# Moving the Strassen weight-quarter sums of the MLP from the vector engine to GpSimd, with the vector schedule adjusted around them

A Trainium2 kernel in raw Bass, reviewed for correctness before it was run.

## The reference

~~~python
import jax, jax.numpy as jnp
from jax import lax
import numpy as np
D_MODEL = 1024
BATCH = 1
SEQ = 128
DEPTH = 2
DEC_BATCH = 1
DEC_SEQ = 512
PAST_LEN = 128
GRID_W = 64
HEAD_DIM = 64
NA_HEADS = 4
NA_WIN_ROWS = 8
NA_WIN_COLS = 16
NA_QCOLS = 16
NA_KCOLS = 32
POOL_GROUPS = 4
POOL_GW = 64
POOL_WINDOWS = (2, 4, 8, 16)
MLA_HEADS = 4
MLA_Q_RANK = 256
MLA_KV_RANK = 128
MLA_NOPE = 64
MLA_ROPE = 32
MLA_V = 64
SWA_HEADS = 4
SWA_KV_HEADS = 2
SWA_WINDOW = 128
SWA_BLOCK = 128
D_FF = 4 * D_MODEL
Q_BLOCK = 128
ROPE_THETA = 10000.0
EPS = 1e-6
NEG = -1e30
IN_SIZES = (NA_HEADS * HEAD_DIM, NA_HEADS * HEAD_DIM, NA_HEADS * HEAD_DIM,
            POOL_GROUPS * POOL_GW,
            MLA_Q_RANK, MLA_KV_RANK, MLA_ROPE,
            SWA_HEADS * HEAD_DIM, SWA_KV_HEADS * HEAD_DIM, SWA_KV_HEADS * HEAD_DIM)
IN_COLS = sum(IN_SIZES)
MIX_WIDTH = NA_HEADS * HEAD_DIM + POOL_GROUPS * POOL_GW + MLA_HEADS * MLA_V + SWA_HEADS * HEAD_DIM
kernel_name = 'hybrid_dit_parallel_heads_step'
def rms_norm(x, g):
    xf = x.astype(jnp.float32)
    xf = xf * lax.rsqrt(jnp.mean(xf * xf, axis=-1, keepdims=True) + EPS)
    return (xf * g.astype(jnp.float32)).astype(x.dtype)
def adaln(cond, w, b):
    return jnp.split(jax.nn.silu(cond) @ w + b, 6, axis=-1)
def axial_rope(x, rows, cols):
    half = x.shape[-1] // 2
    quarter = half // 2
    freqs = ROPE_THETA ** (-jnp.arange(quarter, dtype=jnp.float32) / quarter)
    def rotate(xa, pos):
        ang = pos.astype(jnp.float32)[:, None] * freqs
        cos = jnp.cos(ang)[:, None, :]
        sin = jnp.sin(ang)[:, None, :]
        x1, x2 = xa[..., :quarter], xa[..., quarter:]
        return jnp.concatenate([x1 * cos - x2 * sin, x1 * sin + x2 * cos], axis=-1)
    xf = x.astype(jnp.float32)
    out = jnp.concatenate([rotate(xf[..., :half], rows), rotate(xf[..., half:], cols)], axis=-1)
    return out.astype(x.dtype)
def rope_tail(x, start, rows, cols):
    return jnp.concatenate([x[..., :start], axial_rope(x[..., start:], rows, cols)], axis=-1)
def dense_attention(q, k, v, sink=None):
    b, nq, h, dk = q.shape
    scale = dk ** -0.5
    qb = q.reshape(b, nq // Q_BLOCK, Q_BLOCK, h, dk).swapaxes(0, 1)
    def block(qi):
        s = jnp.einsum('bqhd,bkhd->bhqk', qi, k).astype(jnp.float32) * scale
        if sink is not None:
            s_sink = jnp.broadcast_to(sink.astype(jnp.float32)[None, :, None, None], s.shape[:-1] + (1,))
            p = jax.nn.softmax(jnp.concatenate([s, s_sink], axis=-1), axis=-1)[..., :-1]
        else:
            p = jax.nn.softmax(s, axis=-1)
        return jnp.einsum('bhqk,bkhd->bqhd', p.astype(v.dtype), v)
    out = lax.map(block, qb)
    return out.swapaxes(0, 1).reshape(b, nq, h, v.shape[-1])
def neighbourhood_attention(q, k, v, ctx_k, ctx_v, rpb):
    b, n, h, d = q.shape
    rows = n // GRID_W
    wr = min(NA_WIN_ROWS, rows)
    ncb = GRID_W // NA_QCOLS
    qr = jnp.arange(rows)
    key_rows = jnp.clip(qr - wr // 2, 0, rows - wr)[:, None] + jnp.arange(wr)[None, :]
    qcol = jnp.arange(GRID_W).reshape(ncb, NA_QCOLS)
    col_start = jnp.clip(qcol - NA_WIN_COLS // 2, 0, GRID_W - NA_WIN_COLS)
    key_cols = jnp.clip(col_start[:, :1], 0, GRID_W - NA_KCOLS) + jnp.arange(NA_KCOLS)[None, :]
    nk = wr * NA_KCOLS
    def gather(x):
        xg = x.reshape(b, rows, GRID_W, h, d)
        blk = xg[:, key_rows[:, None, :, None], key_cols[None, :, None, :]]
        return blk.reshape(b, rows, ncb, nk, h, d)
    kb, vb = gather(k), gather(v)
    qg = q.reshape(b, rows, ncb, NA_QCOLS, h, d)
    inside = (key_cols[:, None, :] >= col_start[:, :, None]) & (key_cols[:, None, :] < col_start[:, :, None] + NA_WIN_COLS)
    mask = jnp.broadcast_to(inside[:, :, None, :], (ncb, NA_QCOLS, wr, NA_KCOLS)).reshape(ncb, NA_QCOLS, nk)
    dr = key_rows - qr[:, None] + NA_WIN_ROWS - 1
    dc = jnp.clip(key_cols[:, None, :] - qcol[:, :, None] + NA_WIN_COLS - 1, 0, 2 * NA_WIN_COLS - 2)
    bias = rpb[:, dr[:, None, None, :, None], dc[None, :, :, None, :]]
    bias = bias.transpose(1, 2, 0, 3, 4, 5).reshape(rows, ncb, h, NA_QCOLS, nk).astype(jnp.float32)
    scale = d ** -0.5
    s_loc = jnp.einsum('brcqhd,brckhd->brchqk', qg, kb).astype(jnp.float32) * scale + bias
    s_loc = jnp.where(mask[None, None, :, None, :, :], s_loc, NEG)
    s_ctx = jnp.einsum('brcqhd,blhd->brchql', qg, ctx_k).astype(jnp.float32) * scale
    p = jax.nn.softmax(jnp.concatenate([s_loc, s_ctx], axis=-1), axis=-1).astype(v.dtype)
    out = (jnp.einsum('brchqk,brckhd->brcqhd', p[..., :nk], vb)
           + jnp.einsum('brchql,blhd->brcqhd', p[..., nk:], ctx_v))
    return out.reshape(b, n, h, d)
def window_attention(q, k, v, ctx_k, ctx_v, sink):
    b, n, hq, d = q.shape
    nb = n // SWA_BLOCK
    g = hq // SWA_KV_HEADS
    qb = q.reshape(b, nb, SWA_BLOCK, SWA_KV_HEADS, g, d)
    def band(x):
        xp = jnp.pad(x, ((0, 0), (SWA_BLOCK, SWA_BLOCK), (0, 0), (0, 0)))
        xp = xp.reshape(b, nb + 2, SWA_BLOCK, SWA_KV_HEADS, d)
        return jnp.concatenate([xp[:, :nb], xp[:, 1:nb + 1], xp[:, 2:]], axis=2)
    kb, vb = band(k), band(v)
    kl = 3 * SWA_BLOCK
    qpos = jnp.arange(n).reshape(nb, SWA_BLOCK)
    kpos = (jnp.arange(nb)[:, None] - 1) * SWA_BLOCK + jnp.arange(kl)[None, :]
    valid = ((kpos[:, None, :] >= 0) & (kpos[:, None, :] < n)
             & (jnp.abs(kpos[:, None, :] - qpos[:, :, None]) <= SWA_WINDOW))
    scale = d ** -0.5
    s_loc = jnp.einsum('bnqhgd,bnjhd->bnhgqj', qb, kb).astype(jnp.float32) * scale
    s_loc = jnp.where(valid[None, :, None, None, :, :], s_loc, NEG)
    s_ctx = jnp.einsum('bnqhgd,blhd->bnhgql', qb, ctx_k).astype(jnp.float32) * scale
    s_sink = jnp.broadcast_to(sink.astype(jnp.float32).reshape(SWA_KV_HEADS, g)[None, None, :, :, None, None],
                              s_loc.shape[:-1] + (1,))
    p = jax.nn.softmax(jnp.concatenate([s_loc, s_ctx, s_sink], axis=-1), axis=-1).astype(v.dtype)
    out = (jnp.einsum('bnhgqj,bnjhd->bnqhgd', p[..., :kl], vb)
           + jnp.einsum('bnhgql,blhd->bnqhgd', p[..., kl:-1], ctx_v))
    return out.reshape(b, n, hq, d)
def multiscale_pool(x, w_pool, scale):
    b, n, _ = x.shape
    xf = x.astype(jnp.float32)
    t = jnp.arange(n)
    outs = []
    for gi, w in enumerate(POOL_WINDOWS):
        xg = xf[..., gi * POOL_GW:(gi + 1) * POOL_GW]
        cs = jnp.pad(jnp.cumsum(xg, axis=1), ((0, 0), (1, 0), (0, 0)))
        lo = jnp.clip(t - w // 2, 0, n)
        hi = jnp.clip(t - w // 2 + w, 0, n)
        mean = (cs[:, hi] - cs[:, lo]) / (hi - lo).astype(jnp.float32)[None, :, None]
        outs.append(mean - xg)
    pooled = jnp.stack(outs, axis=2).astype(x.dtype)
    y = jnp.einsum('bngc,gce->bnge', pooled, w_pool).reshape(b, n, POOL_GROUPS * POOL_GW)
    return y * scale
def project_mixers(h, p):
    b, n, _ = h.shape
    offs = np.cumsum(IN_SIZES)[:-1].tolist()
    (na_q, na_k, na_v, pool_in, mla_cq, mla_ckv, mla_kpe,
     swa_q, swa_k, swa_v) = jnp.split(h @ p['w_in'], offs, axis=-1)
    heads = lambda z, nh: z.reshape(b, n, nh, -1)
    na = (rms_norm(heads(na_q, NA_HEADS), p['na_q_norm']),
          rms_norm(heads(na_k, NA_HEADS), p['na_k_norm']),
          heads(na_v, NA_HEADS))
    mla_q = rms_norm(heads(rms_norm(mla_cq, p['mla_q_a_norm']) @ p['mla_w_uq'], MLA_HEADS), p['mla_q_norm'])
    ckv = rms_norm(mla_ckv, p['mla_kv_norm'])
    swa = (rms_norm(heads(swa_q, SWA_HEADS), p['swa_q_norm']),
           rms_norm(heads(swa_k, SWA_KV_HEADS), p['swa_k_norm']),
           heads(swa_v, SWA_KV_HEADS))
    return na, pool_in, mla_q, ckv, mla_kpe, swa
def mla_expand_kv(ckv, kpe, p):
    b, n, _ = ckv.shape
    kv = (ckv @ p['mla_w_ukv']).reshape(b, n, MLA_HEADS, MLA_NOPE + MLA_V)
    k_pe = jnp.broadcast_to(kpe[:, :, None, :], (b, n, MLA_HEADS, MLA_ROPE))
    k = rms_norm(jnp.concatenate([kv[..., :MLA_NOPE], k_pe], axis=-1), p['mla_k_norm'])
    return k, kv[..., MLA_NOPE:]
def channel_mlp(x, shift, scale, gate, p):
    h = rms_norm(x, p['norm2']) * (1 + scale) + shift
    z = jax.nn.relu(h @ p['mlp_w1'])
    return x + gate * ((z * z) @ p['mlp_w2'])
def context_layer(x, mod, p):
    sh1, sc1, g1, sh2, sc2, g2 = mod
    h = rms_norm(x, p['norm1']) * (1 + sc1) + sh1
    b, n, _ = h.shape
    (na_q, na_k, na_v), pool_in, mla_q, ckv, kpe, (sq, sk, sv) = project_mixers(h, p)
    o_na = dense_attention(na_q, na_k, na_v)
    o_pool = multiscale_pool(pool_in, p['pool_w'], p['pool_scale'])
    mk, mv = mla_expand_kv(ckv, kpe, p)
    o_mla = dense_attention(mla_q, mk, mv)
    rep = SWA_HEADS // SWA_KV_HEADS
    o_swa = dense_attention(sq, jnp.repeat(sk, rep, axis=2), jnp.repeat(sv, rep, axis=2), sink=p['swa_sink'])
    mixed = jnp.concatenate([o_na.reshape(b, n, -1), o_pool, o_mla.reshape(b, n, -1), o_swa.reshape(b, n, -1)], axis=-1)
    x = x + g1 * (mixed @ p['w_out'])
    return channel_mlp(x, sh2, sc2, g2, p), (na_k, na_v, ckv, kpe, sk, sv)
def latent_layer(x, mod, cache, rows, cols, p):
    sh1, sc1, g1, sh2, sc2, g2 = mod
    c_na_k, c_na_v, c_ckv, c_kpe, c_swa_k, c_swa_v = cache
    h = rms_norm(x, p['norm1']) * (1 + sc1) + sh1
    b, n, _ = h.shape
    (na_q, na_k, na_v), pool_in, mla_q, ckv, kpe, (sq, sk, sv) = project_mixers(h, p)
    o_na = neighbourhood_attention(na_q, na_k, na_v, c_na_k, c_na_v, p['na_rpb'])
    o_pool = multiscale_pool(pool_in, p['pool_w'], p['pool_scale'])
    mk, mv = mla_expand_kv(ckv, kpe, p)
    ck, cv = mla_expand_kv(c_ckv, c_kpe, p)
    q = rope_tail(mla_q, MLA_NOPE, rows, cols)
    mk = rope_tail(mk, MLA_NOPE, rows, cols)
    o_mla = dense_attention(q, jnp.concatenate([mk, ck], axis=1), jnp.concatenate([mv, cv], axis=1))
    o_swa = window_attention(axial_rope(sq, rows, cols), axial_rope(sk, rows, cols), sv, c_swa_k, c_swa_v, p['swa_sink'])
    mixed = jnp.concatenate([o_na.reshape(b, n, -1), o_pool, o_mla.reshape(b, n, -1), o_swa.reshape(b, n, -1)], axis=-1)
    x = x + g1 * (mixed @ p['w_out'])
    return channel_mlp(x, sh2, sc2, g2, p)
def setup_inputs(seed: int = 0) -> dict:
    key = jax.random.key(seed)
    keys = jax.random.split(key, 40)
    ki = iter(range(40))
    def normal(shape, scale):
        return jax.random.normal(keys[next(ki)], shape, jnp.float32) * scale
    def gain(shape):
        return 1.0 + normal(shape, 0.05)
    d = D_MODEL
    return {
        'x_prompt': normal((BATCH, SEQ, d), 1.0),
        'x_sample': normal((DEC_BATCH, DEC_SEQ, d), 1.0),
        'cache_na_k': normal((DEC_BATCH, DEPTH, PAST_LEN, NA_HEADS, HEAD_DIM), 1.0),
        'cache_na_v': normal((DEC_BATCH, DEPTH, PAST_LEN, NA_HEADS, HEAD_DIM), 1.0),
        'cache_mla_ckv': normal((DEC_BATCH, DEPTH, PAST_LEN, MLA_KV_RANK), 1.0),
        'cache_mla_kpe': normal((DEC_BATCH, DEPTH, PAST_LEN, MLA_ROPE), 1.0),
        'cache_swa_k': normal((DEC_BATCH, DEPTH, PAST_LEN, SWA_KV_HEADS, HEAD_DIM), 1.0),
        'cache_swa_v': normal((DEC_BATCH, DEPTH, PAST_LEN, SWA_KV_HEADS, HEAD_DIM), 1.0),
        'c': normal((DEC_BATCH, d), 1.0),
        'c_ctx': normal((d,), 1.0),
        'norm1': gain((DEPTH, d)),
        'norm2': gain((DEPTH, d)),
        'w_ada': normal((DEPTH, d, 6 * d), 0.5 * d ** -0.5),
        'b_ada': normal((DEPTH, 6 * d), 0.02),
        'w_in': normal((DEPTH, d, IN_COLS), d ** -0.5),
        'w_out': normal((DEPTH, MIX_WIDTH, d), MIX_WIDTH ** -0.5),
        'na_q_norm': gain((DEPTH, HEAD_DIM)),
        'na_k_norm': gain((DEPTH, HEAD_DIM)),
        'na_rpb': normal((DEPTH, NA_HEADS, 2 * NA_WIN_ROWS - 1, 2 * NA_WIN_COLS - 1), 0.5),
        'pool_w': normal((DEPTH, POOL_GROUPS, POOL_GW, POOL_GW), POOL_GW ** -0.5),
        'pool_scale': gain((DEPTH, POOL_GROUPS * POOL_GW)),
        'mla_q_a_norm': gain((DEPTH, MLA_Q_RANK)),
        'mla_w_uq': normal((DEPTH, MLA_Q_RANK, MLA_HEADS * (MLA_NOPE + MLA_ROPE)), MLA_Q_RANK ** -0.5),
        'mla_kv_norm': gain((DEPTH, MLA_KV_RANK)),
        'mla_w_ukv': normal((DEPTH, MLA_KV_RANK, MLA_HEADS * (MLA_NOPE + MLA_V)), MLA_KV_RANK ** -0.5),
        'mla_q_norm': gain((DEPTH, MLA_NOPE + MLA_ROPE)),
        'mla_k_norm': gain((DEPTH, MLA_NOPE + MLA_ROPE)),
        'swa_q_norm': gain((DEPTH, HEAD_DIM)),
        'swa_k_norm': gain((DEPTH, HEAD_DIM)),
        'swa_sink': normal((DEPTH, SWA_HEADS), 1.0),
        'mlp_w1': normal((DEPTH, d, D_FF), d ** -0.5),
        'mlp_w2': normal((DEPTH, D_FF, d), D_FF ** -0.5),
    }
def reference(x_prompt, x_sample, cache_na_k, cache_na_v, cache_mla_ckv, cache_mla_kpe, cache_swa_k, cache_swa_v,
              c, c_ctx, norm1, norm2, w_ada, b_ada, w_in, w_out, na_q_norm, na_k_norm, na_rpb, pool_w, pool_scale,
              mla_q_a_norm, mla_w_uq, mla_kv_norm, mla_w_ukv, mla_q_norm, mla_k_norm, swa_q_norm, swa_k_norm,
              swa_sink, mlp_w1, mlp_w2):
    n_lat = x_sample.shape[1]
    t = jnp.arange(n_lat, dtype=jnp.int32)
    rows, cols = t // GRID_W, t % GRID_W
    xp, xs = x_prompt, x_sample
    st_na_k, st_na_v, st_ckv, st_kpe, st_swa_k, st_swa_v = [], [], [], [], [], []
    for l in range(DEPTH):
        p = {
            'norm1': norm1[l], 'norm2': norm2[l], 'w_in': w_in[l], 'w_out': w_out[l],
            'na_q_norm': na_q_norm[l], 'na_k_norm': na_k_norm[l], 'na_rpb': na_rpb[l],
            'pool_w': pool_w[l], 'pool_scale': pool_scale[l],
            'mla_q_a_norm': mla_q_a_norm[l], 'mla_w_uq': mla_w_uq[l], 'mla_kv_norm': mla_kv_norm[l],
            'mla_w_ukv': mla_w_ukv[l], 'mla_q_norm': mla_q_norm[l], 'mla_k_norm': mla_k_norm[l],
            'swa_q_norm': swa_q_norm[l], 'swa_k_norm': swa_k_norm[l], 'swa_sink': swa_sink[l],
            'mlp_w1': mlp_w1[l], 'mlp_w2': mlp_w2[l],
        }
        mod_ctx = adaln(c_ctx, w_ada[l], b_ada[l])
        xp, (k_na, v_na, ckv, kpe, k_swa, v_swa) = context_layer(xp, mod_ctx, p)
        st_na_k.append(k_na)
        st_na_v.append(v_na)
        st_ckv.append(ckv)
        st_kpe.append(kpe)
        st_swa_k.append(k_swa)
        st_swa_v.append(v_swa)
        mod_lat = adaln(c[:, None, :], w_ada[l], b_ada[l])
        cache_l = (cache_na_k[:, l], cache_na_v[:, l], cache_mla_ckv[:, l], cache_mla_kpe[:, l],
                   cache_swa_k[:, l], cache_swa_v[:, l])
        xs = latent_layer(xs, mod_lat, cache_l, rows, cols, p)
    na_k_new = jnp.stack(st_na_k, axis=1)
    na_v_new = jnp.stack(st_na_v, axis=1)
    mla_ckv_new = jnp.stack(st_ckv, axis=1)
    mla_kpe_new = jnp.stack(st_kpe, axis=1)
    swa_k_new = jnp.stack(st_swa_k, axis=1)
    swa_v_new = jnp.stack(st_swa_v, axis=1)
    return (xp, xs, na_k_new, na_v_new, mla_ckv_new, mla_kpe_new, swa_k_new, swa_v_new)
_drawn_inputs = setup_inputs
def setup_inputs(seed=0):
    import zlib
    import numpy as np
    out = dict(_drawn_inputs(seed))
    spreads = {}
    factors = {'cache_na_k': 5.052,
     'cache_na_v': 4.02,
     'cache_mla_ckv': 8.0,
     'cache_mla_kpe': 8.0,
     'cache_swa_k': 6.552,
     'cache_swa_v': 5.232,
     'na_q_norm': 8.0,
     'na_rpb': 7.365,
     'pool_scale': 6.432,
     'mla_q_a_norm': 8.0,
     'mla_q_norm': 8.0,
     'mla_k_norm': 8.0,
     'swa_q_norm': 8.0,
     'swa_sink': 64.0}
    for name, (base, spread) in spreads.items():
        noise = np.random.default_rng([zlib.crc32(name.encode()), seed]).standard_normal(out[name].shape)
        drawn = base * np.exp(spread * noise) if base else spread * noise
        out[name] = __import__('jax').numpy.asarray(drawn.astype(out[name].dtype))
    for name, factor in factors.items():
        out[name] = (out[name] * factor).astype(out[name].dtype)
    return out
~~~

## The kernel before

This version passed the check below.

Parts that the change does not touch are left out, as marked.

~~~python
from contextlib import ExitStack
import numpy as np
import concourse.bass as bass
from concourse import mybir
ALU = mybir.AluOpType
ACT = mybir.ActivationFunctionType
AX_X = mybir.AxisListType.X
F32 = mybir.dt.float32
F32R = mybir.dt.float32r
P = 128
D = 1024
KC = D // P
DEPTH = 2
CTX, LAT, PAST = 128, 512, 128
NTOK = CTX + LAT
NT = NTOK // P
HALF = NTOK // 2
WIDE = CTX + LAT // 2
GRID_W = 64
ROWS = LAT // GRID_W
HD = 64
D_FF = 4 * D
EPS = 1e-6
NEG = -1e30
THETA = 10000.0
POOL_WINDOWS = (2, 4, 8, 16)
PAD = 8
SEG = CTX + LAT + 4 * PAD
KV_RANK, Q_RANK, NOPE, ROPE, DV = 128, 256, 64, 32, 64
QK = NOPE + ROPE
SCALE = HD ** -0.5
SCALE_C = QK ** -0.5
COLS = {"naq": 0, "nak": 256, "nav": 512, "pool": 768, "cq": 1024, "ckv": 1280, "swq": 1440, "swkv": 1696}
KPE = 1408
UW = 256
WU = KC * UW
CKV_W = 160
GROUPS = 8
GC = D_FF // P // GROUPS
AR, AC = 4, 256
ADA_GROUPS = (2, 0, 3, 1)
OWN, OVER_MIX, FIRST, ROOM = 2, 2, 6, 10
AFTER_X = OWN + OVER_MIX + FIRST
# ... lines 44 to 55 left out
CQ_BANKS = (4, 5, 0, 6, 7)
NCB, QC, KCOLS = 4, 16, 32
KEY_START = [min(max(min(max(QC * b - 8, 0), GRID_W - 16), 0), GRID_W - KCOLS) for b in range(NCB)]
R_ADA, R_N1, R_N2, R_PS, R_C, NVEC = 0, 48, 56, 64, 66, 82
SHIFT1, SCALE1, GATE1, SHIFT2, SCALE2, GATE2 = (8 * i for i in range(6))
H_DVE = (0, 1, 4, 6)
GAINS = {"na_q_norm": 64, "na_k_norm": 64, "swa_q_norm": 64, "swa_k_norm": 64, "mla_q_a_norm": 256,
         "mla_q_norm": 96, "mla_k_norm": 96, "mla_kv_norm": 128, "swa_sink": 4}
GAIN_AT = dict(zip(GAINS, np.cumsum([0, *GAINS.values()])[:-1].tolist()))
NGAIN = sum(GAINS.values())
# ... lines 66 to 75 left out
BW = 512
NBLK = {"w1": 7, "w2": 4}
MLP0, MLP_UNITS = 13, 32
W1_PER_LAYER = 2 * GROUPS
PLAIN = 2
SEVEN = W1_PER_LAYER - PLAIN
RING0 = MLP0 + PLAIN
RING_PAD_AT, RING_PAD = MLP0 + MLP_UNITS - 2, 6
W1_ORDER = ("11", "s2", "s1", "s3", "12", "22", "s4")
X_ORDER = ("b11", "b21", "t1", "t4", "t2", "t3", "b22")
X_MADE = ("b11", "b12", "t1", "b21", "b22", "t2", "t3", "t4")
XW = NTOK // 2 + 2
# ... lines 88 to 124 left out
def hybrid_kernel(nc, a, o):
# ... lines 126 to 189 left out
    XM = 4 * XW
# ... lines 191 to 241 left out
    H_HI, H_LO = KC * NTOK, 2 * KC * NTOK
# ... lines 243 to 249 left out
    with ctx:
        ps = ctx.enter_context(nc.psum_tensor("ps", [P, 4096], F32))
        rpb_pad = nc.dram_tensor("rpb_pad", (DEPTH, 60, 64), F32).ap()
        nav_rows = nc.dram_tensor("nav_rows", (DEPTH, LAT, 256), F32).ap()
        def sem(name):
            return ctx.enter_context(nc.semaphore(name))
# ... lines 256 to 322 left out
        def blocks_of(n):
            return 1 if is_plain(n) else NBLK.get(units[n][1], 1)
        def splits(n, b=None):
            return sum(blocks_of(m) for m in range(n)) + (blocks_of(n) if b is None else b + 1)
        def ring_index(n, b):
# ... lines 328 to 333 left out
        def block_source(n, b):
# ... lines 335 to 340 left out
            return quarter(n, name)
        def quarter(n, name):
            v = w_raw[:, n % 2, :].rearrange("p (k c) -> p k c", k=KC)
            r, k = int(name[0]) - 1, int(name[1]) - 1
# ... lines 345 to 375 left out
        def wait_unit_done(eng, n):
            u = units[n]
            l, kind = u[0], u[1]
            if kind in ("w1", "w2"):
                g, j = u[2], u[3]
                if kind == "w1":
                    eng.wait_ge(plain_done, 2 * PLAIN * l + 2 * j + 2)
                else:
                    eng.wait_ge(y_done, (l * GROUPS + g) * KC + 4 * j + 4)
# ... lines 385 to 392 left out
        NORMS = ("cq", "ckv", "q", "k", "naq", "nak", "swq", "swkv")
# ... lines 394 to 451 left out
        IN_ATTENTION = 20
        LAG = {"C": 2, "AD": 3}
# ... lines 454 to 456 left out
        TWO_BANKS = [(("turn", (k - 5) // 4) if k >= 5 and k % 4 == 1 else None, ("unit", k) if k < 16 else None)
                     for k in range(18)]
        ONE_BANK = [(("turn", k // 5), None) if k % 5 == 4 else (None, ("unit", k - k // 5)) for k in range(20)]
        FIRST_TICKS = []
# ... lines 461 to 471 left out
        SEGMENTS = ((0, 0, CTX), (1, CTX, NTOK))
# ... lines 473 to 492 left out
        def _(sp):
            def row(ap, n):
                return ap.rearrange("(r c) -> r c", r=n)
            def load_weights(n):
                if n >= len(units):
                    return
                if n >= 2:
                    sp.wait_ge(w_lo_ready, splits(n - 2))
                u = units[n]
                l, kind = u[0], u[1]
                dst = w_raw[:, n % 2, :]
                if kind == "up":
                    sp.dma_start(dst[:, 0:768].rearrange("p (k c) -> p k c", k=2),
                                 a["mla_w_uq"][l].rearrange("(k p) c -> p k c", p=P)).then_inc(w_dma[n % 2], 16)
                    sp.dma_start(dst[:, 768:1280], a["mla_w_ukv"][l]).then_inc(w_dma[n % 2], 16)
                    return
                if kind == "w2":
                    g, j = u[2], u[3]
                    src = a["mlp_w2"][l, 512 * g:512 * g + 512, 512 * j:512 * j + 512]
                    sp.dma_start(dst.rearrange("p (k c) -> p k c", k=GC),
                                 src.rearrange("(k p) c -> p k c", p=P)).then_inc(w_dma[n % 2], 16)
                    return
                if kind == "wo":
                    src = a["w_out"][l, :, UW * u[2]:UW * u[2] + UW]
                    dst = dst.rearrange("p (k c) -> p k c", k=KC)
                    sp.dma_start(dst[:, 0:6, :], src[0:768].rearrange("(k p) c -> p k c", p=P)).then_inc(w_dma[n % 2], 16)
                    for h in range(2):
                        r = 768 + P * h
                        sp.dma_start(dst[HD * h:HD * h + HD, 6:8, :], src[r:r + P].rearrange("(k p) c -> p k c", p=HD))\
                          .then_inc(w_dma[n % 2], 16)
                    return
                if kind == "w1":
# ... lines 525 to 528 left out
                sp.dma_start(dst[:, 0:unit_width(n)].rearrange("p (k c) -> p k c", k=KC),
                             src.rearrange("(k p) c -> p k c", p=P)).then_inc(w_dma[n % 2], 16)
            def load_ada(u):
                before, place = ada_before(u), ada_place(u)
# ... lines 533 to 557 left out
            for l in range(DEPTH):
                U = 45 * l
# ... lines 560 to 636 left out
            sp.wait_ge(out_st0, 48 * DEPTH)
            sp.wait_ge(out_st1, 16 * DEPTH)
        @block.gpsimd
        def _(pool):
            do = Linked(pool, pool_chain)
            do(pool.memset(ident[:, :], 0.0))
            do(pool.memset(ones[:, :], 1.0))
            do(pool.memset(cond[:, :, :], 0.0))
            do(pool.memset(pool_w[:, :, :], 0.0))
            do(pool.memset(gcol[64:128, :], 1.0))
            do(pool.affine_select(out=ident[:, :], in_=ident[:, :], compare_op=ALU.not_equal, fill=1.0,
                                  base=0, pattern=[[-1, P]], channel_multiplier=1), consts_set)
            do(pool.memset(rpb_in[:, :, :], 0.0))
            for l in range(DEPTH):
                pool.dma_start(rpb_in[:, l, 16:47], a["na_rpb"][l].rearrange("r h c -> (r h) c")).then_inc(rpb_dma, 16)
            pool.wait_ge(rpb_dma, 16 * DEPTH)
            for l in range(DEPTH):
                pool.dma_start(rpb_pad[l], rpb_in[:, l, :]).then_inc(rpb_dma, 16)
            pool.wait_ge(rpb_dma, 32 * DEPTH)
            def normalise(l, kinds):
                for pair in [p for kind in kinds for p in attention_pairs(kind)]:
                    i = pair_at[(l, *pair)]
                    pool.wait_ge(rinv_ready, i + 1)
                    v = probs(i, pair)
                    do(pool.tensor_tensor(v, v, rinv[:, i % 3, :].unsqueeze(2).broadcast_to(list(v.shape)), ALU.mult),
                       p_normed)
                    if pair[0] == "A" and pair[1] in (None, 0, 1) and pair[2] == 1:
                        b = 1 if pair[1] is None else pair[1] + 2
                        if b == 1:
                            pool.wait_ge(bias_scaled, l + 1)
                        elif b > 1:
                            pool.wait_ge(max_ready, signals(pair_at[(l, "A", b - 2, 1)]))
                        build_table(do, pool, b, table_ready)
            for l in range(DEPTH):
                normalise(l, "C")
                pool.wait_ge(p_read, proj_at[(l, "swkv", NT - 1)] + 1)
                do(pool.tensor_copy(d_v[:, 0:NT, :], st[:, 0, :, 128:256]), dv_ready)
                pool.wait_ge(t_done, trans_ix.at[(l, "swk", 0)] + 1)
                pool.wait_ge(out_st1, 16 * (l + 1))
                for s, e in ((0, PAD), (PAD + CTX, CTX + 3 * PAD), (SEG - PAD, SEG)):
                    do(pool.memset(pool_in[:, :, s:e], 0.0), pool_zeroed if e == SEG else None)
                pool.wait_ge(m_act, acc_ix.last_reader(acc_ix.at[(l, "pool", 0)])[1])
                pool.wait_ge(m_done, acc_ix.at[(l, "pool", 1)] + 1)
                window_sums(do, pool, l, 0, pool_t0, pool_t1, pool_rc0)
                normalise(l, "AD")
        @block.scalar
        def _(act):
            do = Linked(act, act_chain)
            def copy(out, in_, sem=None, scale=None):
                if scale is None:
                    do(nc.scalar.activation(out, in_, ACT.Copy), sem)
                else:
                    do(nc.scalar.activation(out, in_, ACT.Copy, scale=scale), sem)
            def split_hi(n):
                if n >= len(units):
                    return
                act.wait_ge(w_dma[n % 2], dma_count(n))
                if n >= 2:
                    wait_unit_done(act, n - 2)
                w = unit_width(n)
                copy(w_hi[:, n % 2, 0:w], w_raw[:, n % 2, 0:w], w_hi_ready)
            def split_hi_block(n, b):
                if b == 0:
                    act.wait_ge(w_dma[n % 2], dma_count(n))
                if units[n][1] == "w1" and W1_ORDER[b][0] == "s":
                    act.wait_ge(sums_ready, 4 * seven_index(n) + int(W1_ORDER[b][1]))
                wait_ring(act, n, b)
                copy(ring_block(w_hi, n, b), block_source(n, b), w_hi_ready)
            def ada_tick(first, k):
                unit = ada_ticks_of(first)[k][1]
                if unit and unit[1] % 4 == 3:
                    u = first + unit[1]
                    act.wait_ge(ada_used, u + 1)
                    if u >= 4:
                        act.wait_ge(ada_turned, u // 4)
                    copy(ada_row[:, :], bank(ada_acc_bank(first, unit[1])), ada_rows)
            def ada_ticks(first, ks):
                for k in ks:
                    ada_tick(first, k)
            def square_x(nrm, c):
                if c >= 2:
                    act.wait_ge(sum_used, (KC - 2) * (nrm - 1) + max(c - 2, 1))
                do(nc.scalar.activation(sqs[nrm % 2][c % 2], xT[:, c, :], ACT.Square), sq_ready)
            def load_sqrt():
                do(nc.scalar.activation(warm[:, :], ones[:, 0:1], ACT.Sqrt))
            def root_x(nrm):
                act.wait_ge(mean_ready, nrm + 1)
                do(nc.scalar.activation(tok_rstd, tok_rstd, ACT.Sqrt), sqrt_ready)
            def take_rstd(l, which="rstd"):
                i = acc_ix.at[(l, which)]
                act.wait_ge(m_done, i + 1)
                do(nc.scalar.activation(rstds[which == "rstd2"][:, :].rearrange("p (a n) -> p a n", a=2), acc_view(i), ACT.Copy), m_act)
            def first_norm(l):
                if l:
# ... lines 731 to 794 left out
            def turn(l, n, part):
                i = trans_ix.at[(l, n, part)]
                act.wait_ge(t_done, i + 1)
                if n == "cq":
                    copy(cqT_hi[:, part, :], trans_view(i, NTOK), t_hi)
                elif n == "ckv":
                    copy(ckvT_hi[:, :], trans_view(i, NTOK + PAST), t_hi)
                elif n == "q":
                    copy(c_q[0:QK, part, :], trans_view(i, NTOK)[0:QK], t_act, scale=gcol[0:QK, 0:1])
                elif n == "k":
                    copy(c_k[0:QK, part, :], trans_view(i, NTOK + PAST)[0:QK], t_act, scale=gcol[0:QK, 1:2])
                elif n == "naq":
                    v = trans_view(i, NTOK)
                    copy(a_q[:, part, 0:CTX], v[:, 0:CTX])
                    copy(a_q[:, part, CTX:NTOK].rearrange("p (b r c) -> p r b c", b=NCB, r=ROWS),
                         v[:, CTX:NTOK].rearrange("p (r b c) -> p r b c", r=ROWS, b=NCB), t_act)
                elif n == "swq":
                    v = trans_view(i, NTOK)
                    r = 64 * part
                    copy(d_q[r:r + 64, 0, :], v[0:64])
                    copy(d_q[r:r + 64, 1, :], v[64:128], t_act)
                elif n == "nak":
                    copy(a_k[:, part, :], trans_view(i, NTOK + PAST), t_act)
                else:
# ... lines 819 to 877 left out
            for l in range(DEPTH):
                U = 45 * l
# ... lines 880 to 958 left out
                for c in range(KC):
                    if c == 0:
                        split_hi(U + 10)
                    elif c % 2 and c < KC - 1:
                        split_hi(U + 11 + c // 2)
                    act.wait_ge(m_dve, acc_ix.last_reader(acc_ix.at[(l, "wo", c)])[1])
# ... lines 965 to 979 left out
                root_x(2 * l + 1)
                split_hi(U + MLP0 + 1)
                take_rstd(l, "rstd2")
                def copy_p1(n):
# ... lines 984 to 988 left out
                def square_z(n, row, turn_at):
                    u = units[n]
                    slot = GC * (u[2] % 2) + 2 * u[3] + row
                    z = z_raw[:, slot, :]
                    act.wait_ge(z_scaled, 2 * w1_index(n) + turn_at)
                    for m, s, e in SEGMENTS:
                        do(nc.scalar.activation(z[:, s:e], z[:, s:e], ACT.Relu, bias=z_shift[:, row, m:m + 1],
                                                scale=-1.0 if row and not is_plain(n) else 1.0))
                    do(nc.scalar.activation(z_hi[:, slot, :], z, ACT.Square))
                    do(nc.scalar.activation(z, z, ACT.Square), z_squared)
                p0 = U + MLP0
                square_z(p0, 0, 1)
                square_z(p0, 1, 2)
# ... lines 1002 to 1006 left out
                square_z(p0 + 1, 1, 2)
                for n in range(p0 + 2, U + MLP0 + MLP_UNITS):
                    nxt = n + 1
                    if units[n][1] == "w1":
                        split_hi_block(nxt, 0)
                        copy_p1(n)
# ... lines 1013 to 1015 left out
                            for b in range(3):
                                split_hi_block(nxt + 1, b)
                        square_z(n, 1, 1)
                        if blocks_of(nxt + 1) == 7:
                            split_hi_block(nxt + 1, 3)
                        square_z(n, 0, 2)
                    elif n == U + MLP0 + MLP_UNITS - 1:
                        split_hi(nxt)
                    else:
                        for b in range(4 if blocks_of(nxt) == 7 else 0, blocks_of(nxt)):
                            split_hi_block(nxt, b)
            for c in range(KC):
                i = trans_ix.at[("out", c)]
                act.wait_ge(t_done, i + 1)
                copy(y_out[:, :, P * c:P * c + P], trans_view(i, NTOK).rearrange("p (t n) -> p t n", t=NT), t_act)
        @block.vector
        def _(dve):
            do = Linked(dve, dve_chain)
            V = nc.vector
            def f32(ap):
                return ap.bitcast(F32)
            def split_lo(n):
                if n >= len(units):
                    return
                dve.wait_ge(w_hi_ready, splits(n))
                w = unit_width(n)
                do(V.tensor_tensor(w_lo[:, n % 2, 0:w], w_raw[:, n % 2, 0:w], f32(w_hi[:, n % 2, 0:w]),
                                   ALU.subtract), w_lo_ready)
            def split_lo_blocks(n, bs):
                for b in bs:
                    dve.wait_ge(w_hi_ready, splits(n, b))
                    do(V.tensor_tensor(ring_block(w_lo, n, b), block_source(n, b), f32(ring_block(w_hi, n, b)), ALU.subtract),
                       w_lo_ready)
            def sum_quarters(n, which):
                dve.wait_ge(w_dma[n % 2], dma_count(n))
                q = {i: w_sum[:, i - 1, :].rearrange("p (k c) -> p k c", k=4) for i in range(1, 5)}
                for i in which:
                    one, two = {1: (quarter(n, "21"), quarter(n, "22")), 2: (q[1], quarter(n, "11")),
                                3: (quarter(n, "11"), quarter(n, "21")), 4: (q[2], quarter(n, "12"))}[i]
                    do(V.tensor_tensor(q[i], one, two, ALU.add), sums_ready)
            def ada_tick(first, k):
                turned = ada_ticks_of(first)[k][0]
                if turned:
                    u = first + 4 * turned[1]
                    l, c = ada_unit_place(u)
                    dve.wait_ge(ada_turned, u // 4 + 1)
                    m = mod[:, l % 2, c:c + 4, :]
                    do(V.tensor_reduce(m, bank(ada_banks(first)[1]).rearrange("p (c j m) -> p c m j", c=4, j=4)[:, :, 0:2, :],
                                       AX_X, ALU.add), ada_reduced)
                    do(V.tensor_tensor(m, m, vcol[:, l, R_ADA + c:R_ADA + c + 4].unsqueeze(2).broadcast_to([P, 4, 2]),
                                       ALU.add), mod_ready)
            def ada_ticks(first, ks):
                for k in ks:
                    ada_tick(first, k)
            def add_square(nrm, c):
                rstd = rstds[nrm % 2]
                if 0 < c < KC - 1:
                    dve.wait_ge(sq_ready, KC * (nrm - 1) + c + 1)
                    two = sqs[nrm % 2]
                    do(V.tensor_tensor(rstd[:, :], two[0] if c == 1 else rstd[:, :], two[c % 2], ALU.add), sum_used)
            def mean(nrm):
                l = nrm // 2
                if nrm:
                    i = acc_ix.at[(l, ("sum1", "sum2")[nrm % 2])]
                    dve.wait_ge(m_done, i + 1)
                    do(V.tensor_reduce(tok_rstd, bank(acc_banks(i), 2 * NT).rearrange("p (a t) -> p t a", a=2), AX_X, ALU.add),
                       m_dve)
                else:
                    dve.wait_ge(x_squared, NT)
                do(V.tensor_scalar(tok_rstd, tok_rstd, 1.0 / D, EPS, ALU.mult, ALU.add), mean_ready)
            def invert(nrm):
                dve.wait_ge(sqrt_ready, nrm + 1)
                do(V.reciprocal(tok_rstd, tok_rstd), tok_ready)
            def scales(nrm, c=0, n=KC):
                l, which = nrm // 2, nrm % 2
                sc, g = (SCALE1, SCALE2)[which] + c, (R_N1, R_N2)[which] + c
                do(V.scalar_tensor_tensor(acol[:, c:c + n, :], mod[:, l % 2, sc:sc + n, :], 1.0,
                                          vcol[:, l, g:g + n].unsqueeze(2).broadcast_to([P, n, 2]), ALU.add, ALU.mult),
                   acol_ready)
            def combine_one(l, i):
# ... lines 1096 to 1098 left out
            def combine_rest(l, i):
                dve.wait_ge(x_scaled, 16 * l + 4 * i + 3)
                x = {name: x_of("raw", name)[:, i, 0:HALF] for name in X_MADE}
                do(V.tensor_tensor(x["t2"], x["t1"], x["b22"], ALU.add))
                if i < KC // 2 - 1:
                    do(V.tensor_tensor(x["t3"], x["b22"], x["b12"], ALU.subtract))
# ... lines 1105 to 1110 left out
            def low_halves(l, i, names):
                for name in names:
                    dve.wait_ge(x_hi_ready, 8 * (4 * l + i) + X_MADE.index(name) + 1)
                    do(V.tensor_tensor(x_of("lo", name)[:, i, :], x_of("raw", name)[:, i, :], f32(x_of("hi", name)[:, i, :]),
                                       ALU.subtract), x_lo_ready)
# ... lines 1116 to 1124 left out
            def h_of(l):
                nrm, sh, rstd = 2 * l, SHIFT1, rstds[0]
                dve.wait_ge(m_act, acc_ix.last_reader(acc_ix.at[(l, "rstd")])[1])
                def lo(c):
                    dve.wait_ge(h_hi_ready, KC * l + c + 1)
                    if c not in H_DVE:
                        do(V.tensor_tensor(h_lo[:, c, :], hf[:, c % 4, :], f32(h_hi[:, c, :]), ALU.subtract), h_lo_ready)
                        return
                    for m, s, e in SEGMENTS:
                        do(V.scalar_tensor_tensor(h_lo[:, c, s:e], hf[:, c % 4, s:e], mod[:, l % 2, sh + c, m:m + 1],
                                                  f32(h_hi[:, c, s:e]), ALU.add, ALU.subtract), h_lo_ready if m else None)
                for c in range(KC):
                    if c == 2:
# ... lines 1138 to 1155 left out
            def norm(l, n):
# ... lines 1157 to 1163 left out
                if n == "swkv":
                    hs = hs.rearrange("p (t h) -> p t h", h=2)
                do(V.tensor_reduce(hs, sq_of(n), AX_X, ALU.add))
                do(V.tensor_scalar(hstat[:, :], hstat[:, :], 1.0 / w, EPS, ALU.mult, ALU.add), st_mean)
                dve.wait_ge(st_sqrt, norm_at(l, n) + 1)
                do(V.reciprocal(hstat[:, :], hstat[:, :]))
# ... lines 1170 to 1184 left out
                if n == "q":
                    x = q_st[:, 1:NT, :].rearrange("p t (h c) -> p t h c", h=4)[:, :, :, NOPE:QK]
                elif n == "k":
                    x = k_st[:, 1:NT, :, NOPE:QK]
                elif n == "swq":
# ... lines 1190 to 1289 left out
            for l in range(DEPTH):
                U = 45 * l
# ... lines 1292 to 1347 left out
                for d in range(KC):
                    j = d // 2
                    if d % 2:
                        combine_one(l, j)
                        low_halves(l, j, ("b11", "b12") if d == KC - 1 else ("b11",))
                    elif d == 0:
                        split_lo(U + 10)
                    i = acc_ix.at[(l, "wo", d)]
# ... lines 1356 to 1364 left out
                    if d % 2 and d < KC - 1:
                        split_lo(U + 11 + j)
                        combine_rest(l, j)
                        low_halves(l, j, ("b12", "b21", "b22"))
                    elif d and d % 2 == 0:
                        low_halves(l, j - 1, ("t1", "t2", "t3", "t4"))
                mean(2 * l + 1)
                invert(2 * l + 1)
                low_halves(l, 3, ("t1", "t2", "t3", "t4"))
                split_lo(U + MLP0 + 1)
                def z_slot(n, row):
                    u = units[n]
                    return GC * (u[2] % 2) + 2 * u[3] + row
                def take_plain(n, row):
                    dve.wait_ge(plain_done, 2 * PLAIN * l + 2 * units[n][3] + row + 1)
                    v = ps[:, 1024 * row:1024 * row + 1024].rearrange("p (a n) -> p a n", a=2)
                    do(V.tensor_copy(z_shift[:, row, :], v[:, 0, HALF:XW]))
# ... lines 1382 to 1388 left out
                def take_22(n):
                    gg = l * GROUPS + units[n][2]
                    if gg >= 2:
                        dve.wait_ge(y_done, (gg - 1) * KC)
                    dve.wait_ge(prod_done, 7 * seven_index(n) + 4)
                    do(V.tensor_tensor(us[1][:, :], us[0][:, :], bank(3, HALF), ALU.add), u_read)
                    do(V.tensor_copy(z_shift[:, 1, :], bank(2, XW)[:, HALF:XW]))
                    do(V.tensor_tensor(z_raw[:, z_slot(n, 1), HALF:NTOK], us[1][:, :], bank(2, HALF), ALU.add), u_read)
                def take_11(n):
                    dve.wait_ge(prod_done, 7 * seven_index(n) + 5)
                    do(V.tensor_copy(z_shift[:, 0, :], bank(0, XW)[:, HALF:XW]))
                    do(V.tensor_tensor(z_raw[:, z_slot(n, 0), 0:HALF], bank(0, HALF), rstds[1][:, 0:HALF], ALU.mult), u_read)
                def take_21(n):
                    z = z_raw[:, z_slot(n, 1), :]
                    dve.wait_ge(prod_done, 7 * seven_index(n) + 6)
                    do(V.tensor_tensor(z_shift[:, 1, :], z_shift[:, 1, :], bank(3, XW)[:, HALF:XW], ALU.add))
                    do(V.tensor_tensor(z[:, 0:HALF], us[0][:, :], bank(3, HALF), ALU.add), u_read)
                    do(V.tensor_tensor(z, z, rstds[1][:, :], ALU.mult), z_scaled)
                def take_12(n):
                    z = z_raw[:, z_slot(n, 0), HALF:NTOK]
                    dve.wait_ge(prod_done, 7 * seven_index(n) + 7)
                    do(V.tensor_tensor(z, us[0][:, :], bank(2, HALF), ALU.add), u_read)
                    do(V.tensor_tensor(z, z, rstds[1][:, HALF:NTOK], ALU.mult), z_scaled)
                def low_z(n, row, turn_at):
                    slot = z_slot(n, row)
                    dve.wait_ge(z_squared, 2 * w1_index(n) + turn_at)
                    do(V.tensor_tensor(z_lo[:, slot, :], z_raw[:, slot, :], f32(z_hi[:, slot, :]), ALU.subtract), z_lo_ready)
                def add_y(n, dd):
                    u = units[n]
                    d = 4 * u[3] + dd
                    if u[2] == GROUPS - 1 and l + 1 < DEPTH:
                        for c in {5: (1, 2), 6: (3, 4), 7: (5, 6)}.get(d, ()):
                            add_square(2 * (l + 1), c)
                    dve.wait_ge(y_done, (l * GROUPS + u[2]) * KC + d + 1)
                    b = 4 + 2 * (d % 2)
                    add_gated(d, mod[:, l % 2, GATE2 + d, :], b, y_read)
                p0 = U + MLP0
                dve.wait_ge(m_act, acc_ix.last_reader(acc_ix.at[(l, "rstd2")])[1])
                take_plain(p0, 0)
                sum_quarters(p0 + 2, (1, 2))
                take_plain(p0, 1)
                low_z(p0, 0, 1)
                sum_quarters(p0 + 2, (3, 4))
                low_z(p0, 1, 2)
                split_lo_blocks(p0 + 2, (0, 1))
                take_plain(p0 + 1, 0)
                split_lo_blocks(p0 + 2, (2, 3))
                low_z(p0 + 1, 0, 1)
                take_plain(p0 + 1, 1)
                split_lo_blocks(p0 + 2, (4, 5, 6))
                low_z(p0 + 1, 1, 2)
                for n in range(p0 + 2, p0 + MLP_UNITS):
                    nxt = n + 1
                    if units[n][1] == "w1":
                        seven = blocks_of(nxt + 1) == 7
                        if n > p0 + 2:
                            add_y(n - 1, 3)
                        split_lo_blocks(nxt, (0,))
                        if seven and n > p0 + 4:
                            sum_quarters(nxt + 1, (1, 2))
                        take_u(n)
                        split_lo_blocks(nxt, (1, 2))
                        if n == p0 + 4:
                            sum_quarters(nxt + 1, (1, 2))
                        elif seven and n > p0 + 4:
                            sum_quarters(nxt + 1, (3, 4))
                        take_22(n)
                        split_lo_blocks(nxt, (3,))
                        take_11(n)
                        if n == p0 + 4:
                            sum_quarters(nxt + 1, (3, 4))
                        if n == p0 + 2:
                            sum_quarters(nxt + 1, (1, 2))
                        elif seven:
                            split_lo_blocks(nxt + 1, (0, 1))
                        take_21(n)
                        take_12(n)
                        if n == p0 + 2:
                            sum_quarters(nxt + 1, (3, 4))
                        elif seven:
                            split_lo_blocks(nxt + 1, (2,))
                    elif units[n - 1][1] == "w1":
                        low_z(n - 1, 1, 1)
                        add_y(n, 0)
                        if blocks_of(nxt) == 7:
                            split_lo_blocks(nxt, (0,) if n == p0 + 3 else (3,))
                            low_z(n - 1, 0, 2)
                            add_y(n, 1)
                            split_lo_blocks(nxt, (1, 2, 3, 4, 5) if n == p0 + 3 else (4, 5))
                            add_y(n, 2)
                            split_lo_blocks(nxt, (6,))
                        else:
                            low_z(n - 1, 0, 2)
                            add_y(n, 1)
                            add_y(n, 2)
                            split_lo_blocks(nxt, (0,))
                            add_y(n, 3)
                            split_lo_blocks(nxt, (1, 2, 3))
                    else:
                        for dd in range(4):
                            add_y(n, dd)
                            if n == p0 + MLP_UNITS - 1:
                                if dd == 1:
                                    split_lo(nxt)
                            else:
                                split_lo_blocks(nxt, (dd,))
        @block.tensor
        def _(pe):
            M = nc.tensor
            did = {"p": 0, "t": 0, "m": 0, "y": 0, "ada": 0, "pair": 0}
            def quiet():
                if did["p"]:
                    pe.wait_ge(p_read, did["p"])
# ... lines 1502 to 1575 left out
            def ada_ticks(first, ks):
                for k in ks:
                    ada_tick(first, k)
            def token_sums(l, part, which="sum1"):
                out = bank(acc_banks(acc_ix.at[(l, which)]), 2 * NT)
                nrm = 2 * l + (which == "sum2")
                x, ready, count = ((rstds[nrm % 2], sum_used, (KC - 2) * nrm),
                                   (sqs[nrm % 2][(KC - 1) % 2], sq_ready, KC * nrm))[part]
# ... lines 1584 to 1588 left out
                if part:
                    last.then_inc(m_done, 1)
            def spread_rstd(l, which="rstd"):
                begin_acc((l, which))
                pe.wait_ge(tok_ready, 2 * l + 1 + (which == "rstd2"))
                b = acc_banks(acc_ix.at[(l, which)])
                for t in range(NT):
                    for s, e in ((P * t, P * t + P),) if t != 2 else ((P * t, HALF), (HALF, P * t + P)):
# ... lines 1597 to 1620 left out
            def project_cq(l, n, ks):
                s = n % 2
                pe.wait_ge(w_lo_ready, splits(n))
                w = [x[:, s, :].rearrange("p (k c) -> p k c", k=KC) for x in (w_hi, w_lo)]
                if ks[0] == 0:
# ... lines 1626 to 1640 left out
            def project(l, n, name, tiles=range(NT)):
                s = n % 2
                pe.wait_ge(w_lo_ready, splits(n))
                for t in tiles:
                    i = proj_at[(l, name, t)]
# ... lines 1646 to 1758 left out
            for l in range(DEPTH):
                U = 45 * l
# ... lines 1761 to 1809 left out
                pe.wait_ge(p_read, did["p"])
                pe.wait_ge(w_lo_ready, splits(U + 8))
                for c in range(2):
                    out = begin_acc((l, "pool", c))
# ... lines 1814 to 1841 left out
                def w_out(d, ks, order=(4, 5, 0, 1, 2, 3, 6, 7)):
                    n = U + 9 + d // 2
                    pe.wait_ge(w_lo_ready, splits(n))
                    w = [x[:, n % 2, :].rearrange("p (k c) -> p k c", k=KC) for x in (w_hi, w_lo)]
                    if ks[0] == 0:
# ... lines 1847 to 1869 left out
                def product(n, block_name, x_name, b, more=False):
                    i = W1_ORDER.index(block_name)
                    pe.wait_ge(w_lo_ready, splits(n, i))
                    w = [ring_block(x, n, i) for x in (w_hi, w_lo)]
                    for k in range(4):
# ... lines 1875 to 1879 left out
                def plain_row(n, row, ks):
                    pe.wait_ge(w_lo_ready, splits(n))
                    w = [x[:, n % 2, :].rearrange("p (k c) -> p k c", k=KC)[:, :, P * row:P * row + P] for x in (w_hi, w_lo)]
                    for k in ks:
# ... lines 1884 to 1890 left out
                    if ks[-1] == KC - 1:
                        last.then_inc(plain_done, 1)
                def products(n):
                    i = seven_index(n)
# ... lines 1895 to 1925 left out
                for n in range(first + PLAIN, first + MLP_UNITS):
# ... lines 1927 to 1931 left out
                    else:
                        pe.wait_ge(z_lo_ready, (gg + 1) * GC)
                        for dd in range(4):
# ... lines 1935 to 1937 left out
                            if i >= 2:
                                pe.wait_ge(y_read, i - 1)
                            pe.wait_ge(w_lo_ready, splits(n, dd))
                            w = [ring_block(x, n, dd) for x in (w_hi, w_lo)]
                            b = 4 + 2 * (d % 2)
# ... lines 1943 to 1983 left out
_INS = ["x_prompt", "x_sample", "cache_na_k", "cache_na_v", "cache_mla_ckv", "cache_mla_kpe", "cache_swa_k",
# ... lines 1985 to 1987 left out
_OUTS = {"y_prompt": (1, CTX, D), "y_sample": (1, LAT, D), "na_k_new": (1, DEPTH, CTX, 4, HD),
         "na_v_new": (1, DEPTH, CTX, 4, HD), "mla_ckv_new": (1, DEPTH, CTX, KV_RANK),
         "mla_kpe_new": (1, DEPTH, CTX, ROPE), "swa_k_new": (1, DEPTH, CTX, 2, HD), "swa_v_new": (1, DEPTH, CTX, 2, HD)}
def kernel(**inputs):
# ... lines 1992 to 1997 left out
    a = {n[3:]: nc.dram_tensor(n, v.shape, F32, kind="ExternalInput").ap() for n, v in arrays.items()}
    o = {n: nc.dram_tensor(f"out_{n}", s, F32, kind="ExternalOutput").ap() for n, s in _OUTS.items()}
# ... lines 2000 to 2003 left out
~~~

## The change

The four sums of weight quarters that each seven-product `w1` unit needs are taken off the busy vector queue and run on GpSimd, which is idle during the MLP. GpSimd waits for the unit's DMA and for the previous unit's low halves, so that `w_sum` can be overwritten, then raises `sums_ready` as before. The vector engine loses its interleaved `sum_quarters` calls.

~~~diff
--- before.py
+++ after.py
@@ -666,8 +666,22 @@
                             pool.wait_ge(bias_scaled, l + 1)
                         elif b > 1:
                             pool.wait_ge(max_ready, signals(pair_at[(l, "A", b - 2, 1)]))
                         build_table(do, pool, b, table_ready)
+            def sum_quarters(n):
+                if units[n][2:] == (1, 0):
+                    pool.wait_ge(plain_done, 2 * PLAIN * units[n][0] + 1)
+                    last = None
+                else:
+                    last = max(m for m in range(n) if units[m][1] == "w1")
+                pool.wait_ge(w_dma[n % 2], dma_count(n))
+                q = {i: w_sum[:, i - 1, :].rearrange("p (k c) -> p k c", k=4) for i in range(1, 5)}
+                for i in range(1, 5):
+                    one, two = {1: (quarter(n, "21"), quarter(n, "22")), 2: (q[1], quarter(n, "11")),
+                                3: (quarter(n, "11"), quarter(n, "21")), 4: (q[2], quarter(n, "12"))}[i]
+                    if last is not None:
+                        pool.wait_ge(w_lo_ready, splits(last, W1_ORDER.index(f"s{i}")))
+                    do(pool.tensor_tensor(q[i], one, two, ALU.add), sums_ready)
             for l in range(DEPTH):
                 normalise(l, "C")
                 pool.wait_ge(p_read, proj_at[(l, "swkv", NT - 1)] + 1)
                 do(pool.tensor_copy(d_v[:, 0:NT, :], st[:, 0, :, 128:256]), dv_ready)
@@ -678,8 +692,11 @@
                 pool.wait_ge(m_act, acc_ix.last_reader(acc_ix.at[(l, "pool", 0)])[1])
                 pool.wait_ge(m_done, acc_ix.at[(l, "pool", 1)] + 1)
                 window_sums(do, pool, l, 0, pool_t0, pool_t1, pool_rc0)
                 normalise(l, "AD")
+                for n in range(45 * l + MLP0 + PLAIN, 45 * l + MLP0 + MLP_UNITS):
+                    if units[n][1] == "w1":
+                        sum_quarters(n)
         @block.scalar
         def _(act):
             do = Linked(act, act_chain)
             def copy(out, in_, sem=None, scale=None):
@@ -1045,15 +1062,8 @@
                 for b in bs:
                     dve.wait_ge(w_hi_ready, splits(n, b))
                     do(V.tensor_tensor(ring_block(w_lo, n, b), block_source(n, b), f32(ring_block(w_hi, n, b)), ALU.subtract),
                        w_lo_ready)
-            def sum_quarters(n, which):
-                dve.wait_ge(w_dma[n % 2], dma_count(n))
-                q = {i: w_sum[:, i - 1, :].rearrange("p (k c) -> p k c", k=4) for i in range(1, 5)}
-                for i in which:
-                    one, two = {1: (quarter(n, "21"), quarter(n, "22")), 2: (q[1], quarter(n, "11")),
-                                3: (quarter(n, "11"), quarter(n, "21")), 4: (q[2], quarter(n, "12"))}[i]
-                    do(V.tensor_tensor(q[i], one, two, ALU.add), sums_ready)
             def ada_tick(first, k):
                 turned = ada_ticks_of(first)[k][0]
                 if turned:
                     u = first + 4 * turned[1]
@@ -1424,12 +1434,10 @@
                     add_gated(d, mod[:, l % 2, GATE2 + d, :], b, y_read)
                 p0 = U + MLP0
                 dve.wait_ge(m_act, acc_ix.last_reader(acc_ix.at[(l, "rstd2")])[1])
                 take_plain(p0, 0)
-                sum_quarters(p0 + 2, (1, 2))
                 take_plain(p0, 1)
                 low_z(p0, 0, 1)
-                sum_quarters(p0 + 2, (3, 4))
                 low_z(p0, 1, 2)
                 split_lo_blocks(p0 + 2, (0, 1))
                 take_plain(p0 + 1, 0)
                 split_lo_blocks(p0 + 2, (2, 3))
@@ -1443,30 +1451,18 @@
                         seven = blocks_of(nxt + 1) == 7
                         if n > p0 + 2:
                             add_y(n - 1, 3)
                         split_lo_blocks(nxt, (0,))
-                        if seven and n > p0 + 4:
-                            sum_quarters(nxt + 1, (1, 2))
                         take_u(n)
                         split_lo_blocks(nxt, (1, 2))
-                        if n == p0 + 4:
-                            sum_quarters(nxt + 1, (1, 2))
-                        elif seven and n > p0 + 4:
-                            sum_quarters(nxt + 1, (3, 4))
                         take_22(n)
                         split_lo_blocks(nxt, (3,))
                         take_11(n)
-                        if n == p0 + 4:
-                            sum_quarters(nxt + 1, (3, 4))
-                        if n == p0 + 2:
-                            sum_quarters(nxt + 1, (1, 2))
-                        elif seven:
+                        if seven:
                             split_lo_blocks(nxt + 1, (0, 1))
                         take_21(n)
                         take_12(n)
-                        if n == p0 + 2:
-                            sum_quarters(nxt + 1, (3, 4))
-                        elif seven:
+                        if seven and n > p0 + 2:
                             split_lo_blocks(nxt + 1, (2,))
                     elif units[n - 1][1] == "w1":
                         low_z(n - 1, 1, 1)
                         add_y(n, 0)
~~~

## The check

The check is the build for the chip, then a run in the instruction-level simulator with its race detector on. The run must end, and the outputs must be finite and agree with the reference within bounds. The ways it can end:

A. it passes
B. a data race: two accesses to the same memory (SBUF, PSUM or DRAM) that nothing orders, a PSUM bank conflict among them
C. a semaphore race: a wait that different increments can meet, or an increment or clear that is not ordered with a wait and can change what the wait sees
D. deadlock or hang: instructions wait on each other for ever, whether the build finds the cycle, the simulator stops, or the run times out
E. NaN or inf turns up in an output or on the way
F. wrong values: finite, but they differ from the reference by more than the check allows
G. a read of memory that was never written or still holds another tile's data, or an access out of bounds
H. the build refuses the kernel: no space, an operand or instruction that the hardware rules do not allow, or a check of the builder such as low-precision accumulation
I. the chip stops the program with an error

## The review, before the run

**Unit order.** `p0` and `p0+1` are the plain `w1` units. From `p0+2` to `p0+29`, seven-block `w1` units alternate with four-block `w2` units, and two `w2` units end the layer. `units[n][2:] == (1, 0)` therefore selects `p0+2`.

**`w_sum` (Pool writes; ACT, DVE and Pool read).**
- Before overwriting sum i, Pool waits `w_lo_ready >= splits(last, W1_ORDER.index(f"s{i}"))`. The DVE split of that block follows ACT's copy, so both readers are covered if the count is exact.
- `q[1]` and `q[2]` are reused inside Pool's chained `do`, so that dependency stays on one engine.
- For `p0+2`, the `plain_done` wait keeps the order that `take_plain(p0, 0)` used to give. Any aliasing of `w_sum` is in hidden lines.

**`w_raw`.** SP reloads a slot after `w_lo_ready >= splits(n - 2)`. That implies all four sums were consumed, again if the count is exact.

**`sums_ready`.** It rises four times per seven-block unit, in the order 1 to 4. ACT's `4 * seven_index(n) + i` still matches, and Pool is now the only incrementer.

**Deadlock.** At `n = p0+2`, DVE now waits for the hi blocks 0 and 1 of `p0+4` before `take_21`.
- ACT copies those blocks before `square_z(n, 1, 1)`.
- Pool's sums 1 and 2 need the unit's DMA and `p0+2`'s blocks 2 and 1; those blocks are already split.
- The ring appears to hold eight blocks, so these two need products 4 and 5 of `p0+2`, and `take_11` has already waited for product 5. No cycle is found.

**Count of `w_lo_ready`: the least trusted place.** Every wait above assumes each block is split exactly once.

The old code took `if n == p0 + 2: sum_quarters(...) elif seven: split_lo_blocks(nxt + 1, (0, 1))`, so the first trip did not split `p0+4`. The new code is plain `if seven:`. At `n = p0+2`, `nxt + 1` is `p0+4` and has seven blocks, so blocks 0 and 1 are split there. The second split was guarded with `n > p0 + 2`; the first was not.

The following `w2` trip, `n = p0+3`, is unchanged:
- `split_lo_blocks(nxt, (0,) if n == p0 + 3 else (3,))`
- `split_lo_blocks(nxt, (1, 2, 3, 4, 5) if n == p0 + 3 else (4, 5))`
- then block 6.

Blocks 0 and 1 of `p0+4` are therefore split twice. That is nine increments where `splits` counts seven.

With B = `splits(p0+3)`, the increments on `p0+4` are 0→B+1, 1→B+2, 0 again→B+3, 1 again→B+4, 2→B+5, 3→B+6, 4→B+7, 5→B+8, 6→B+9.

- PE's `product` for block 1 waits B+2, so nothing orders its read of `w_lo` against the second DVE write of block 1. `y_read` orders only the repeat of block 0, since `add_y(n, 1)` comes before the repeat of block 1.
- PE's wait for block 2 is B+3, which the repeat of block 0 meets. Block 2's write is B+5, so its read is unordered with its write and may see the slot's old contents.
- SP's load of `p0+6` waits B+7, met after block 4. DVE has yet to read quarter "22" from that `w_raw` slot and s4 from `w_sum`. Pool's overwrite of s4 has the same gap.

The excess of two never goes away. In layer 1, where units are single blocks, PE and SP run up to two whole units early, and the second MLP adds two more. Values would probably be wrong as well, but unordered access appears first, in layer 0. DVE is the only incrementer of `w_lo_ready` and works in order, so this is not first a semaphore race. Surplus increments release waits rather than block them.

**Build.** The operands are fp32 SBUF on GpSimd, with no PSUM and the same view shapes as before.

Chances: A 4%, B 82%, C 4%, D 3%, E 1%, F 5%, G 0.5%, H 0.4%, I 0.1%.

Forecast: B.

## The result

The version failed with a data race.

~~~text
RaceCondition: Single-core race (core 0)
READ(w_lo_54) without proper synchronization with prior op WRITE(w_lo_54) which is DVE instruction #475, but this READ is only synchronized with DVE instructions through #474.
Prior Instruction I-6656 : DVE TensorTensor wait:S[w_hi_ready]>=28 out=[dt.float32r@w_lo_54_set:[[4096, 128], [1, 512]]] in=[dt.float32@w_sum_94_set+512:[[2048, 128], [1, 512]], dt.float32@w_hi_53_set:[[4096, 128], [1, 512]]] op=AluOpType.subtract  update:S[w_lo_ready]++1
Current Instruction I-13419 :  PE Matmult out=[dt.float32@ps_set+512:[[4096, 128], [1, 322]]] in=[dt.float32r@x_hi_86_set+5152:[[9016, 128], [1, 322]], dt.float32r@w_lo_54_set:[[4096, 128], [1, 128]]] start_tensor_calc=False stop_tensor_calc=False tile_size=(128, 128) tile_position=(0, 0) 
Prior Instruction Traceback:
  File 
~~~

## The repair

A later version passed the same check. Against the failing version:

~~~diff
--- before.py
+++ after.py
@@ -1451,19 +1451,19 @@
                         seven = blocks_of(nxt + 1) == 7
                         if n > p0 + 2:
                             add_y(n - 1, 3)
                         split_lo_blocks(nxt, (0,))
                         take_u(n)
                         split_lo_blocks(nxt, (1, 2))
                         take_22(n)
                         split_lo_blocks(nxt, (3,))
                         take_11(n)
-                        if seven:
+                        if seven and n > p0 + 2:
                             split_lo_blocks(nxt + 1, (0, 1))
                         take_21(n)
                         take_12(n)
                         if seven and n > p0 + 2:
                             split_lo_blocks(nxt + 1, (2,))
                     elif units[n - 1][1] == "w1":
                         low_z(n - 1, 1, 1)
                         add_y(n, 0)
                         if blocks_of(nxt) == 7:
~~~

## Why

**The fault.** The old vector code read:

`if n == p0 + 2: sum_quarters(nxt + 1, (1, 2))`
`elif seven: split_lo_blocks(nxt + 1, (0, 1))`

The first branch also kept the trip `n == p0 + 2` out of the second. Moving the sums to GpSimd removed that branch, and the rest became a plain `if seven:`. On that trip `nxt + 1` is `p0 + 4`, which has seven blocks, so its blocks 0 and 1 are now split there. The next trip still splits them, through `(0,) if n == p0 + 3 else (3,)` and `(1, 2, 3, 4, 5) if n == p0 + 3 else (4, 5)`. Each of the two blocks is written twice and raises `w_lo_ready` twice.

**The count, in layer 0.**
- Units 0 to 14 have one block each, unit 15 (`p0 + 2`) has seven and unit 16 has four, 26 in all.
- `splits(17, 0)` is therefore 27 and `splits(17, 1)` is 28.
- `splits` grows with every block, so the message's `S[w_hi_ready]>=28` belongs to unit 17, block 1 alone. That block is `s2`.
- The message's input `w_sum_94_set+512` agrees, because it is the second 512-column sum.

DVE's increments on unit 17 are: block 0 → 27, block 1 → 28, block 0 again → 29, block 1 again → 30, block 2 → 31, and so on.

PE's `product` for `s2` waits `splits(n, i)` = 28, which the first write of block 1 already meets. Were DVE #475 that first write, the wait would cover it. The tool says it does not, so #475 is the repeat, at 30.

"Through #474" fits as well. Immediately before the repeat stands `add_y(n, 1)`, which PE has synchronised with through `y_read` while working on unit 16. That identification is an inference, because parts of those loops are left out. The matmul then reads the first 128 columns of the same slot, with no wait that covers the repeat.

**The wider damage.** The excess of two persists. PE's wait for block 2 is 29, which the repeat of block 0 meets, while the block itself is written at 31. SP's reload waits 33, which is met after block 4, with blocks 5 and 6 still unsplit.

**The repair.** The one changed line is `if seven and n > p0 + 2:` before `split_lo_blocks(nxt + 1, (0, 1))`. It restores the old exclusion. Each block of `p0 + 4` is split once, on the `p0 + 3` trip, and the increments again equal `splits`.

This cures the fault, because the duplicate writes and increments no longer exist. Nothing was added merely to quiet the detector. The GpSimd `sum_quarters`, its waits and the guard on block 2 are unchanged in the passing version, so they did not cause the failure.

**Not settled.** The failing run stopped at the race, so no output values are known. The repeat of block 1 probably stores the same bytes, since its inputs appear unchanged by then; a wrong number would come from the later early reads. This is not run.

## On a chip

It would probably do harm: the repeat of block 1 likely rewrites equal values, but PE's wait for block 2 can be met before that block is written, so a matmul could read the slot's old contents and give wrong results without an error. This rests on the counts in the code and on the Trainium skill's "Trainium Architecture — The Big Picture", which says that engines run independently and that unsynchronised access to the same memory is a real hazard. Nothing was run on a chip.

## The review in hindsight

The review was right, and it named the access that the tool reported. The deciding step compared the old and new branches on the first trip: "The old code took `if n == p0 + 2: sum_quarters(...) elif seven: split_lo_blocks(nxt + 1, (0, 1))`, so the first trip did not split `p0+4`." It then checked the following trip and found the same blocks split again.

Numbering the increments led to "nothing orders its read of `w_lo` against the second DVE write of block 1". It also saw that "`y_read` orders only the repeat of block 0", which fits the tool's "only synchronized with DVE instructions through #474".

It chose a data race over a semaphore race because DVE alone raises `w_lo_ready`, in order, and over a deadlock because surplus increments release waits. The outcome agrees with both, though the run stopped at the race. No real flaw shows in the part that decided the case. Its remark that values would probably also be wrong was not tested by the run.

## What to carry to other kernels

When a branch of an `if`/`elif` chain is removed, evaluate what remains on the trip that the branch used to take, because the branch was also the guard of the one below it. Where a counting semaphore numbers work items, count the increments per item over the first, second and steady trips and compare them with the formula that the waits use. Where the waits are of the `wait_ge` kind, as here, an extra increment releases later waits early rather than blocking them, and it can show up as a race on an engine the edit did not touch.
